# A change to a kernel

A Trainium2 kernel in Tile for eight cores. Each change is traced through the code before it is run; then its result is given, and at the end why.

## The inputs

From the reference program:

~~~python
D_MODEL = 2048
BATCH = 1
SEQ = 256
DEPTH = 1
GRID_W = 64
CTX_LEN = 256
RET_HEADS = 8
RET_DK = 128
RET_DV = 128
RET_CHUNK = 128
RET_W = RET_HEADS * RET_DV
MLA_HEADS = 8
MLA_Q_LORA = 512
MLA_KV_LORA = 256
MLA_NOPE = 128
MLA_ROPE = 64
MLA_DV = 128
MLA_W = MLA_HEADS * MLA_DV
Q_BLOCK = 128
MIX_W = RET_W + MLA_W
IN_SIZES = (RET_HEADS * RET_DK, RET_HEADS * RET_DK, RET_W, RET_W, MLA_Q_LORA, MLA_KV_LORA, MLA_ROPE)
IN_W = sum(IN_SIZES)
N_GROUPS = 4
EXPERTS_PER_GROUP = 8
TOP_K = 2
D_EXPERT = 512
ROPE_BASE = 10000.0
EPS = 1e-6
DEEPNORM_ALPHA = (2.0 * DEPTH) ** 0.25
DEEPNORM_BETA = (8.0 * DEPTH) ** -0.25
F32 = jnp.float32
kernel_name = 'hybrid_retention_mla_hmoe_diffusion_block'
~~~

The reference program's inputs, by name, type and shape, before any split over the cores:

~~~text
x: bfloat16 [1, 256, 2048]
c: bfloat16 [1, 2048]
ctx: bfloat16 [1, 256, 2048]
c_ctx: bfloat16 [2048]
w_ada: bfloat16 [1, 2048, 12288]
b_ada: bfloat16 [1, 12288]
w_in: bfloat16 [1, 2048, 4928]
ret_decay: bfloat16 [1, 2, 8]
ret_gn_w: bfloat16 [1, 1024]
mla_q_norm: bfloat16 [1, 512]
mla_kv_norm: bfloat16 [1, 256]
w_uq: bfloat16 [1, 512, 1536]
w_ukv: bfloat16 [1, 256, 2048]
w_o: bfloat16 [1, 2048, 2048]
ln1_w: bfloat16 [1, 2048]
ln1_b: bfloat16 [1, 2048]
router_group_w: bfloat16 [1, 2048, 4]
router_group_b: bfloat16 [1, 4]
router_expert_w: bfloat16 [1, 4, 2048, 8]
router_expert_b: bfloat16 [1, 4, 8]
expert_w_gate: bfloat16 [1, 4, 8, 2048, 512]
expert_w_up: bfloat16 [1, 4, 8, 2048, 512]
expert_w_down: bfloat16 [1, 4, 8, 512, 2048]
ln2_w: bfloat16 [1, 2048]
ln2_b: bfloat16 [1, 2048]
~~~

## The kernel

This version passes the check below. Parts that the changes do not touch are left out, as marked.

~~~python
import numpy as np
from concourse import mybir
from contextlib import ExitStack
import concourse.bass as bass
from concourse.kernels.custom_comms.mesh import (
    tile_mesh_allgather_device as allgather, tile_mesh_alltoall_device as alltoall)
G = [list(range(8))]
ALL = ("core_a", "core_b", "hbm")
BF, F16, F32 = mybir.dt.bfloat16, mybir.dt.float16, mybir.dt.float32
AF = mybir.ActivationFunctionType
OP = mybir.AluOpType
EPS = 1e-6
ALPHA = 2.0 ** 0.25
D = 2048
C = 64
RING = 20
RING2 = 6
FETCH = (5, 1, 6, 3, 48)
def input_shard_spec():
    ex = (None, ("core_a", "core_b"), "hbm", None, None)
    return {
        "expert_w_gate": ex, "expert_w_up": ex, "expert_w_down": ex,
        "w_uq": (None, None, ALL), "w_ukv": (None, None, ALL),
        "ret_decay": (None, None, ALL), "ret_gn_w": (None, ALL),
    }
# ... lines 26 to 28 left out
    def table(width):
        half = width // 2
        fr = 10000.0 ** (-np.arange(0, half, 2, dtype=np.float32) / half)
        cs, sn = [], []
        for p in (rows, cols):
            a = p[:, None].astype(np.float32) * fr[None].astype(np.float32)
            cs += [np.cos(a)]
            sn += [np.sin(a)]
        return np.concatenate(cs, 1), np.concatenate(sn, 1)
# ... lines 38 to 41 left out
def kernel(tc, ins, outs):
    nc = tc.nc
    V, A, P, T, S = nc.vector, nc.scalar, nc.gpsimd, nc.tensor, nc.sync
# ... lines 45 to 66 left out
    with ExitStack() as top:
# ... lines 68 to 74 left out
        def ps(dt=F32):
            return psp.tile([128, 512 if dt == F32 else 1024], dt, name="ps", tag="ps")
        def warm(n):
            for _ in range(n):
                w_ = ps()
                T.matmul(out=w_[:], lhsT=id16, rhs=k16[:, 0:512], start=True, stop=True)
        bulk = []
        def load(o, i, ahead=3, after=None):
            ins_ = S.dma_start(out=o, in_=i)
            if len(bulk) >= ahead:
                tc.add_manual_dep(ins_.ins, bulk[-ahead].ins.name, mybir.DependencyInfo(
                    mybir.DependencyClass.Sync, mybir.DependencyReason.DATA), reason="pace")
            if after is not None:
                tc.add_manual_dep(ins_.ins, after.ins.name, mybir.DependencyInfo(
                    mybir.DependencyClass.Sync, mybir.DependencyReason.DATA), reason="behind the exchange")
            bulk.append(ins_)
            return ins_
        def load_ada(pool, part):
            ts = []
            for hf in range(2):
                t = (pool.tile([128, 8, 256], BF, name="ada%d%d" % (part, hf), offset=4096 * (1 + 2 * part + hf)) if pool is pa
                     else wtile([128, 8, 256]))
                src = ins["w_ada"][0, :, bass.ds(pid * 256 + 2048 * part, 256)].rearrange("(p k) c -> p k c", p=128)
                load(t[:], src[:, 8 * hf:8 * hf + 8, :])
                ts.append(t)
            return ts
        xc = pa.tile([64, 2048], BF, name="xc", offset=0)
        cc = sb.tile([128, 2, 16], BF, name="cc")
        k16 = sb.tile([128, 512], F16, name="k16")
        sel = sb.tile([32, 15, 128], F16, name="csel")
        ropec = p1.tile([128, 2, 192], F32, name="ropec")
        brow = sb.tile([6, 256], BF, name="brow")
# ... lines 107 to 115 left out
        wlx = pa.tile([128, 16, 104], BF, name="wlx", offset=45056)
        load(wlx[:], i=ins["w_in"][0, :, bass.ds(pid * 104 + 4096, 104)].rearrange("(k p) c -> p k c", p=128))
        wlc = pa.tile([128, 16, 40], BF, name="wlc", offset=48384)
        load(wlc[:], ins["w_in"][0, :, bass.ds(pid * 40 + 4608, 40)].rearrange("(k p) c -> p k c", p=128))
        wuq = p1.tile([128, 4, 192], BF, name="wuq")
        load(wuq[:], ins["w_uq"][0].rearrange("(p k) c -> p k c", p=128))
        wukv = p1.tile([128, 2, 256], BF, name="wukv")
# ... lines 123 to 126 left out
        mhalf = sb.tile([128, 8], F32, name="mhalf")
        P.memset(mhalf[:], -0.5)
        dec = p1.tile([128, 2], BF, name="dec")
        P.dma_start(out=dec[:], in_=ins["ret_decay"].rearrange("a b c -> a (b c)").broadcast_to([128, 2]))
        nrm = p1.tile([128, 6], BF, name="nrm")
# ... lines 132 to 135 left out
        one16 = sb.tile([128, 128], F16, name="one16")
        P.memset(one16[:], 1.0)
        dmat = p1.tile([128, 512], F32, name="dmat")
        P.iota(dmat[:].rearrange("p (a b) -> p a b", a=2), pattern=[[-128, 2], [1, 256]], base=0, channel_multiplier=-1,
               allow_small_or_imprecise_dtypes=True)
        def rstd(o, var_eps, n):
            P.tensor_tensor(out=o, in0=var_eps, in1=mhalf[:o.shape[0], 0:n], op=OP.pow)
        KS = 128.0 ** -0.5
        dd, dm = [], []
        for sgn in (0, 1):
            a_ = p1.tile([128, 512], F32, name="dd%d" % sgn, tag="pe%d" % sgn)
            b_ = p1.tile([128, 512], F32, name="dm%d" % sgn)
            V.tensor_scalar(out=a_[:], in0=dmat[:], scalar1=0.0, scalar2=None, op0=OP.max if sgn == 0 else OP.min)
            V.tensor_scalar(out=b_[:], in0=dmat[:], scalar1=0.0, scalar2=KS, op0=OP.is_ge if sgn == 0 else OP.is_le, op1=OP.mult)
            dd.append(a_)
            dm.append(b_)
        lg = p1.tile([128, 6], F32, name="lg")
# ... lines 153 to 155 left out
        sc = pa.tile([128, 2, 16], F32, name="sc", offset=26784)
        sth = pa.tile([128, 2, 16], F32, name="sth", offset=26912)
        sh = sb.tile([128, 16, 2, 2], F16, name="sh")
        A.activation(out=sth[:], in_=cc[:], func=AF.Tanh, scale=0.5)
        st6 = pa.tile([64, 4, 6], F32, name="st6", offset=26624)
        for j in range(4):
            V.bn_stats(out=st6[:, j, :], in_=xc[:, 512 * j:512 * j + 512])
        mv = pa.tile([64, 4], F32, name="mv", offset=26752)
# ... lines 164 to 166 left out
        xn = pa.tile([64, 2048], F16, name="xn", offset=20480)
        xto = pa.tile([128, 16, 64], F16, name="xto", offset=24576)
        pt = ps(F16)
        for hf in range(2):
# ... lines 171 to 176 left out
            if hf:
                pin = V.tensor_copy(o_, pt[:, 512:1024])
            else:
                A.copy(out=o_, in_=pt[:, 0:512])
        xtg = pa.tile([128, 8, 16, 64], F16, name="xtg", offset=28672)
# ... lines 182 to 188 left out
        nlg = p1.tile([128, 4], F32, name="nlg")
        V.tensor_scalar(out=nlg[:, 0:1], in0=lg[:, 1:2], scalar1=-1.0, scalar2=None, op0=OP.mult)
        V.tensor_scalar(out=nlg[:, 2:4], in0=lg[:, 0:2], scalar1=256.0, scalar2=None, op0=OP.mult)
        dk = p1.tile([128, 4, 256], F32, name="dk")
# ... lines 193 to 195 left out
        dtmp = p1.tile([128, 512], F32, name="dtmp")
        A.activation(out=dkc, in_=dmat[:], func=AF.Exp, scale=lg[:, 0:1], bias=nlg[:, 2:3])
        A.activation(out=dtmp[:], in_=dmat[:], func=AF.Exp, scale=nlg[:, 0:1], bias=nlg[:, 3:4])
        id32 = sb.tile([128, 128], F32, name="id32")
        blk32 = sb.tile([128, 128], F32, name="blk32")
# ... lines 201 to 203 left out
        for h in range(2):
            T.matmul(out=pb_[:, 6 * h:6 * h + 6], lhsT=brow[:, 128 * h:128 * h + 128], rhs=id16[:6, :6], start=True, stop=True)
        bcol = sb.tile([128, 6, 2], F32, name="bcol")
        V.tensor_copy(bcol[:].rearrange("p j h -> p h j"), pb_[:, 0:12].rearrange("p (h j) -> p h j", h=2))
        def ada_mm(dst, ts, h, n):
            for k in range(16):
                T.matmul(out=dst, lhsT=ts[k // 8][:, k % 8, 128 * h:128 * h + 128],
                         rhs=sh[:, k, :, 0:n], start=k == 0, stop=k == 15)
        mo = pa.tile([128, 2, 2, 2], F32, name="mo", offset=27040)
# ... lines 213 to 222 left out
        modg = pa.tile([128, 8, 2, 2, 2], F32, name="modg", offset=50944)
# ... lines 224 to 234 left out
        xa = sb.tile([128, 512], F32, name="xa")
        A.activation(out=xa[:], in_=px[:], func=AF.Copy, scale=ALPHA)
        win = pa.tile([128, 16, 512], BF, name="win", offset=53248)
        def load_win(hf, after):
            for j in range(4):
                load(after=after, o=win[:, 8 * hf:8 * hf + 8, 128 * j:128 * j + 128],
                     i=ins["w_in"][0, 1024 * hf:1024 * hf + 1024, bass.ds(pid * 128 + 1024 * j, 128)].rearrange(
                         "(k p) c -> p k c", p=128))
        load_win(0, mo_in)
        xm = pa.tile([128, 16, 2, 256], F16, name="xm", offset=69632)
        eng = "VAVVAVPVVAVVAVPVVAVVAVPVVAVVAVPV"
        for k in range(16):
            for s in range(2):
# ... lines 248 to 251 left out
                if e_ == "A":
                    A.activation(out=o_, in_=i_, func=AF.Identity, bias=shf, scale=scl)
                else:
                    (V if e_ == "V" else P).tensor_scalar(out=o_, in0=i_, scalar1=scl, scalar2=shf, op0=OP.mult, op1=OP.add)
        rope = p1.tile([128, 2, 384], F32, name="rope")
        for th in range(2):
# ... lines 258 to 267 left out
        lat = pa.tile([128, 288], F16, name="lat", offset=49664)
# ... lines 269 to 277 left out
        lx = p1.tile([128, 2, 832], F16, name="lx", tag="lx")
        lc = p1.tile([128, 2, 320], F16, name="lc")
        cnk = p1.tile([128, 2048], F32, name="cnk", tag="t8a")
        cn = cnk[:, 0:1024].rearrange("p (a b) -> p a b", a=2)
        kn = cnk[:, 1024:2048].rearrange("p (a b) -> p a b", a=4)
        ckt = p1.tile([128, 2, 2048], F16, name="ckt", tag="t8b")
        cnt = ckt[:, :, 0:1024].rearrange("p l (a b) -> p l a b", a=4)
        knt = ckt[:, :, 1024:2048].rearrange("p l (a b) -> p l a b", a=2)
        qp = p1.tile([128, 2, 64], F32, name="qp")
        kp = p1.tile([128, 2, 64], F32, name="kp")
# ... lines 288 to 294 left out
        def do_rope(dst, src, th, n, nh, c0, s0):
            w = 4 * nh
            ct = rope[:, th, c0:c0 + w].unsqueeze(1).broadcast_to([128, n, w])
            t1 = p1.tile([128, 256], F32, name="rp1")
            t2 = p1.tile([128, 256], F32, name="rp2")
# ... lines 300 to 308 left out
        nrmf = p1.tile([128, 6], F32, name="nrmf")
# ... lines 310 to 318 left out
        def main_x(hf, th):
            for k in range(8 * hf, 8 * hf + 8):
                T.matmul(out=qkvg[th][:], lhsT=xm[:, k, 0, 128 * th:128 * th + 128], rhs=win[:, k, :],
                         start=k == 0, stop=k == 15)
        def main_c(hf, th):
            for k in range(8 * hf, 8 * hf + 8):
                T.matmul(out=kvc[th][:, 0:256], lhsT=xm[:, k, 1, 128 * th:128 * th + 128],
                         rhs=win[:, k, 128:384], start=k == 0, stop=k == 15)
# ... lines 327 to 330 left out
        def do_rope(dst, src, ct, st, n, w):
            t1 = p1.tile([128, 256], F32, name="rp1")
            t2 = p1.tile([128, 256], F32, name="rp2")
            t1v = t1[:, 0:n * w].rearrange("p (n w) -> p n w", n=n)
            t2v = t2[:, 0:n * w].rearrange("p (n w) -> p n w", n=n)
            V.tensor_tensor(out=t1v, in0=src, in1=ct, op=OP.mult)
            f = w // 4
            for a in range(2):
                v = [x.rearrange("p n (h a f) -> p n h a f", h=2, a=2) for x in (t2v, src, st)]
                for i in range(n) if n * 2 > 4 else [slice(0, n)]:
                    V.tensor_tensor(out=v[0][:, i, :, a, :], in0=v[1][:, i, :, 1 - a, :], in1=v[2][:, i, :, a, :], op=OP.mult)
            V.tensor_tensor(out=dst, in0=t1v, in1=t2v, op=OP.add)
        ss = p1.tile([128, 6], F32, name="ss")
        junk = p1.tile([128, 512], F32, name="junk", tag="pe1")
        junk2 = p1.tile([128, 512], F32, name="junk2", tag="pe0")
# ... lines 346 to 354 left out
        rs = p1.tile([128, 6], F32, name="rs")
        rstd(rs[:, 0:2], ss[:, 0:2], 2)
        kpc = p1.tile([128, 2, 64], F32, name="kpc")
# ... lines 358 to 361 left out
        for i in (0, 1, 4, 5, 2, 3):
            s_, n = srcs[i]
            if i in (0, 1, 4):
                V.tensor_scalar(out=cn[:, i] if i < 2 else kn[:, i - 2], in0=s_, scalar1=rs[:, i:i + 1], scalar2=None, op0=OP.mult)
            else:
                A.activation(out=kn[:, i - 2], in_=s_, func=AF.Copy, scale=rs[:, i:i + 1])
        pha.close()
        ring = phr.enter_context(tc.sbuf_pool(name="ring", bufs=1, reuse_waits="tile"))
        slot = [0]
        order = list(range(RING)) + list(range(8)) + [RING + i for i in range(RING2)]
        order += list(range(8, RING)) + (list(range(RING + RING2)) * 8)
        def wtile(shape):
            o = order[slot[0]]
            pool, o = (ring, o) if o < RING else (rings[0], o - RING)
            t = pool.tile(shape, BF, name="ew%d" % slot[0], offset=4096 * o)
            slot[0] += 1
            return t
        rings = []
        ada25 = [load_ada(ring, j) for j in (2, 3, 4)]
        wo = p1.tile([128, 2, 2048], BF, name="wo")
# ... lines 382 to 384 left out
        gnw = p1.tile([128, 128], BF, name="gnw")
        S.dma_start(out=gnw[:], in_=ins["ret_gn_w"].broadcast_to([128, 128]))
        lrow = p1.tile([4, 4, 512], BF, name="lrow")
        for i, nm in enumerate(("ln1_w", "ln1_b", "ln2_w", "ln2_b")):
            S.dma_start(out=lrow[:, i, :], in_=ins[nm][0].rearrange("(q c) -> q c", q=4))
        rb = sb.tile([32, 36], BF, name="rb")
        S.dma_start(out=rb[:, 0:4], in_=ins["router_group_b"][0:1, :].broadcast_to([32, 4]))
        S.dma_start(out=rb[:, 4:36], in_=ins["router_expert_b"].rearrange("o g e -> o (g e)").broadcast_to([32, 32]))
        rwg = sb.tile([128, 4, 4, 4], BF, name="rwg")
        rwe = sb.tile([128, 4, 4, 4, 8], BF, name="rwe")
# ... lines 395 to 398 left out
        def weights():
            for kind, e in (("gu", 0), ("gu", 1), ("d", 0), ("gu", 2), ("d", 1), ("d", 2), ("gu", 3), ("d", 3)):
                for gu, nm in enumerate(("expert_w_gate", "expert_w_up") if kind == "gu" else ()):
                    for c4 in range(4):
                        w = wtile([128, 4, 512])
                        load(w[:], ins[nm][0, 0, e, 512 * c4:512 * c4 + 512].rearrange("(k p) f -> p k f", p=128))
                        chunks[e, gu, c4] = w
                        yield
                for c4 in range(4 if kind == "d" else 0):
                    if e > 1:
                        w = wtile([128, 4, 512])
                        load(w[:], ins["expert_w_down"][0, 0, e, :, 512 * c4:512 * c4 + 512].rearrange("(k p) f -> p k f", p=128))
                    else:
                        w = wtile([128, 2048])
                        load(w[:], ins["expert_w_down"][0, 0, e, 128 * c4:128 * c4 + 128])
# ... lines 414 to 416 left out
        def fetch(n, after=None):
            i = len(bulk)
            for _, _ in zip(range(n), stream):
                pass
            if after is not None:
                tc.add_manual_dep(bulk[i].ins, after.ins.name, mybir.DependencyInfo(
                    mybir.DependencyClass.Sync, mybir.DependencyReason.DATA), reason="behind the exchange")
        fetch(FETCH[0])
        def mod_cols(j, ts):
            p_ = ps()
            for h in range(2):
                ada_mm(p_[:, 2 * h:2 * h + 2].unsqueeze(2), ts, h, 1)
            c_ = sb.tile([128, 2], F32, name="mc%d" % j)
            pv_ = p_[:, 0:4].rearrange("p (h l) -> p h l", h=2)
            V.tensor_tensor(out=c_[:], in0=pv_[:, :, 0], in1=bcol[:, j], op=OP.add)
            if j == 4:
                V.scalar_tensor_tensor(out=c_[:], in0=c_[:], scalar=1.0, in1=pv_[:, :, 1], op0=OP.add, op1=OP.add)
            else:
                V.tensor_tensor(out=c_[:], in0=c_[:], in1=pv_[:, :, 1], op=OP.add)
            return c_
        mrg = p1.tile([8, 4, 256], F32, name="mrg")
        def mod_rows(cols, name):
            n = len(cols)
            mrow = p1.tile([1, 1024], F32, name=name, tag="t8a")
            for i2 in range(0, n, 2):
                p_ = ps()
                for i in range(i2, min(n, i2 + 2)):
                    for h in range(2):
                        o0 = 256 * (i - i2) + 128 * h
                        T.transpose(out=p_[0:1, o0:o0 + 128], in_=cols[i][:, h:h + 1], identity=id32[:])
                w_ = 256 * min(2, n - i2)
                A.copy(out=mrow[:, 256 * i2:256 * i2 + w_], in_=p_[0:1, 0:w_])
            return mrow
        def spread(row, name):
            hl = p1.tile([8, 2, 256], F16, name="hl" + name)
            P.tensor_copy(hl[:, 0], row)
            P.tensor_tensor(out=hl[:, 1], in0=row, in1=hl[:, 0], op=OP.subtract)
            p_ = ps()
            for b in range(2):
                for l in range(2):
                    T.matmul(out=p_[:, 256 * b:256 * b + 256], lhsT=sel[0:8, 5 + b], rhs=hl[:, l], start=l == 0, stop=l == 1)
            t = sb.tile([128, 512], F32, name=name)
            A.copy(out=t[:], in_=p_[:])
            return t[:]
        def spread_ln(i):
            pw_ = ps()
            T.matmul(out=pw_[:], lhsT=sel[0:4, 4], rhs=lrow[:, i], start=True, stop=True)
            t = sb.tile([128, 512], BF, name="lnw%d" % i)
            A.copy(out=t[:], in_=pw_[:])
            lnw.append(t)
        lnw = []
        def split(dst, src, w):
            A.activation(out=dst[:, 0], in_=src, func=AF.Copy, scale=w)
            V.scalar_tensor_tensor(out=dst[:, 1], in0=src, scalar=w, in1=dst[:, 0], op0=OP.mult, op1=OP.subtract)
# ... lines 471 to 479 left out
        kpt = p1.tile([64, 512], F32, name="kpt")
# ... lines 481 to 498 left out
        qn = p1.tile([128, 256], F32, name="qn")
# ... lines 500 to 504 left out
        kno = p1.tile([128, 512], F32, name="kno")
# ... lines 506 to 512 left out
        qpt = p1.tile([64, 256], F32, name="qpt")
# ... lines 514 to 516 left out
        qk = p1.tile([128, 2, 2, 128], F16, name="qk")
        kc = p1.tile([128, 2, 128], F16, name="kc")
        vv = p1.tile([128, 4, 128], F16, name="vv")
        sg = p1.tile([128, 2, 128], F32, name="sg")
        tg = p1.tile([128, 2, 128], F32, name="tg")
        def rope_main(th):
            A.copy(out=vv[:, 2 + th, :], in_=qkvg[th][:, 256:384])
            A.activation(out=tg[:, th], in_=qkvg[th][:, 384:512], func=AF.Tanh, scale=0.5)
            do_rope(qk[:, th], qkvg[th][:, 0:256].rearrange("p (n w) -> p n w", n=2),
                    rope[:, th, 0:128].unsqueeze(1).broadcast_to([128, 2, 128]),
                    rope[:, th, 128:256].unsqueeze(1).broadcast_to([128, 2, 128]), 2, 128)
        rope_main(0)
        pp = p1.tile([128, 2, 512], F16, name="pp")
        SCL = 192.0 ** -0.5
        psc = [ps(), ps()]
        mxs, pes = [], []
        def scores(th):
            T.matmul(out=psc[th][:], lhsT=qn[:, 128 * th:128 * th + 128], rhs=kno[:], start=True, stop=False)
            T.matmul(out=psc[th][:], lhsT=qpt[:, 128 * th:128 * th + 128], rhs=kpt[:], start=False, stop=True)
            mx = p1.tile([128, 8], F32, name="mx", tag="mx%d" % th)
            V.tensor_reduce(out=mx[:, 0:1], in_=psc[th][:], axis=mybir.AxisListType.X, op=OP.max)
            V.tensor_scalar(out=mx[:, 1:2], in0=mx[:, 0:1], scalar1=-SCL, scalar2=None, op0=OP.mult)
            pe_ = p1.tile([128, 512], F32, name="pe_", tag="pe%d" % th)
            A.activation(out=pe_[:], in_=psc[th][:], func=AF.Exp, scale=SCL, bias=mx[:, 1:2], accum_out=mx[:, 2:3])
            mxs.append(mx)
            pes.append(pe_)
# ... lines 543 to 559 left out
        qkt = p1.tile([128, 768], F16, name="qkt")
        A.copy(out=qkt[:], in_=pq[:, 0:768])
        vm = p1.tile([128, 4, 128], F16, name="vm")
# ... lines 563 to 569 left out
        pt_s = p1.tile([128, 4, 256], F16, name="pt_s")
# ... lines 571 to 574 left out
        at = p1.tile([128, 4, 256], F16, name="at")
        for j2 in range(2):
            pa_ = ps()
            for j in range(2):
                T.matmul(out=pa_[:, 256 * j:256 * j + 256], lhsT=qkt[:, 256 + 128 * (2 * j2 + j):384 + 128 * (2 * j2 + j)],
                         rhs=qkt[:, 0:256], start=True, stop=True)
            V.tensor_tensor(out=at[:, 2 * j2:2 * j2 + 2].rearrange("p a b -> p (a b)"), in0=pa_[:],
                            in1=dk[:, 2 * j2:2 * j2 + 2].rearrange("p a b -> p (a b)"), op=OP.mult)
# ... lines 583 to 591 left out
        mixT = p1.tile([128, 2, 256], F16, name="mixT")
# ... lines 593 to 596 left out
        ret = p1.tile([128, 2, 128], F16, name="ret")
        m2 = p1.tile([128, 2, 4], F32, name="m2")
        on = p1.tile([128, 2, 128], F32, name="on")
        for th in range(2):
            s6 = p1.tile([128, 6], F32, name="s6", tag="s6%d" % th)
# ... lines 602 to 605 left out
        for th in range(2):
            V.scalar_tensor_tensor(out=on[:, th], in0=po[:, 128 * th:128 * th + 128], scalar=m2[:, th, 0:1], in1=sg[:, th],
                                   op0=OP.subtract, op1=OP.mult)
        for th in range(2):
            V.tensor_scalar(out=ret[:, th], in0=on[:, th], scalar1=m2[:, th, 3:4], scalar2=None, op0=OP.mult)
        mcols += [mod_cols(4, ada25[2]), mod_cols(5, ada25[3])]
        pr = ps(F16)
        for th in range(2):
            T.transpose(out=pr[:, 128 * th:128 * th + 128], in_=ret[:, th], identity=id16)
        V.tensor_copy(mixT[:, 0], pr[:, 0:256])
        mrow = mod_rows(mcols, "mrow")
        part = p1.tile([128, 4, 2, 512], F16, name="part")
        recv = p1.tile([128, 4, 2, 512], F16, name="recv", tag="t8b")
        g2b = sb.tile([128, 4, 512], F16, name="g2b")
        g2h = sb.tile([8, 256], F16, name="g2h")
        def spread_gate2(q):
            pg2 = ps()
            for b in range(2):
                T.matmul(out=pg2[:, 256 * b:256 * b + 256], lhsT=sel[0:8, 7 + 2 * q + b], rhs=g2h[:], start=True, stop=True)
            A.copy(out=g2b[:, q], in_=pg2[:])
        with tc.collective(replica_groups=G, shared_outs=[mrg[:], recv[:]], sems=5, stream="wo") as cc_:
            i1 = cc_.remote_dma_broadcast_einops(mrg[:].rearrange("r j c -> r (j c)"), mrow[:],
                                                 remote_sem=cc_.sems[0], repeat="R p f -> S (R p) f")
            i2 = []
            for n in range(4):
                for th in range(2):
                    pw = ps()
                    for j in range(2):
                        T.matmul(out=pw[:], lhsT=mixT[:, j, 128 * th:128 * th + 128], rhs=wo[:, j, 512 * n:512 * n + 512],
                                 start=j == 0, stop=j == 1)
                    if th % 2:
                        pin = A.copy(out=part[:, n, th], in_=pw[:])
                    else:
                        V.tensor_copy(part[:, n, th], pw[:])
                i2.append(cc_.remote_dma_broadcast_einops(recv[:, n], part[:, n], remote_sem=cc_.sems[1 + n],
                                                          rearrange="R (S tl) th c -> S (R tl) th c", sizes={"tl": 16}))
                if n == 0:
                    fetch(FETCH[1], pin)
            cc_.wait_inc(cc_.sems[0], i1, acquire=[mrg[:]])
            gate1 = spread(mrg[:, 0], "gate1")
            spread_ln(0)
            for i in range(1, 4):
                spread_ln(i)
            shift2, scale2 = spread(mrg[:, 1], "shift2"), spread(mrg[:, 2], "scale2")
            P.tensor_copy(g2h[:], mrg[:, 3])
            mix = ps()
            for n in range(4):
                cc_.wait_inc(cc_.sems[1 + n], i2[n], acquire=[recv[:, n]])
                for th in range(2):
                    T.matmul(out=mix[32 * n:32 * n + 32, :], lhsT=sumk[:, 32 * th:32 * th + 32], rhs=recv[:, n, th],
                             start=th == 0, stop=th == 1, skip_group_check=True, tile_position=(0, 32 * n))
        phb.close()
        p2 = ph2.enter_context(tc.sbuf_pool(name="p2", bufs=1, side=right, reuse_waits="tile"))
        rings.append(ph2.enter_context(tc.sbuf_pool(name="ring2", bufs=1, side=right, reuse_waits="tile")))
        fetch(FETCH[2], pin)
        rwf = p2.tile([128, 4, 4, 36], F32, name="rwf")
        V.tensor_copy(rwf[:, :, :, 0:4], rwg[:])
        for g in range(4):
            V.tensor_copy(rwf[:, :, :, 4 + 8 * g:12 + 8 * g], rwe[:, g])
        ida = p2.tile([128, 128], F32, name="ida")
        V.tensor_scalar(out=ida[:], in0=id32[:], scalar1=ALPHA, scalar2=None, op0=OP.mult)
        epsc = p2.tile([128, 1], F32, name="epsc")
        P.memset(epsc[:], EPS)
        def norm_stats(u, pieces=1, before=None):
            s6 = p2.tile([128, 2, 6], F32, name="ls6", tag="ls6")
            m = p2.tile([128, 8], F32, name="lm", tag="lm")
            w = 512 // pieces
            for i in range(pieces):
                if before:
                    before(i)
                V.bn_stats(out=s6[:, i], in_=u[:, w * i:w * i + w])
            V.bn_aggr(out=m[:, 0:2], in_=s6[:, 0:pieces])
            V.scalar_tensor_tensor(out=m[:, 1:2], in0=m[:, 0:1], scalar=m[:, 0:1], in1=m[:, 1:2], op0=OP.mult, op1=OP.add)
            pb = ps()
            T.matmul(out=pb[:, 0:2], lhsT=blk32[:], rhs=m[:, 0:2], start=True, stop=True)
            V.scalar_tensor_tensor(out=m[:, 5:6], in0=pb[:, 0:1], scalar=pb[:, 0:1], in1=epsc[:], op0=OP.mult, op1=OP.subtract)
            V.tensor_scalar(out=m[:, 2:3], in0=pb[:, 1:2], scalar1=m[:, 5:6], scalar2=None, op0=OP.subtract)
            rstd(m[:, 3:4], m[:, 2:3], 1)
            V.tensor_copy(m[:, 4:5], pb[:, 0:1])
            return m[:, 4:5], m[:, 3:4]
        def spread_all_gate2():
            for q in range(4):
                spread_gate2(q)
        def affine_norm(dst, u, w, b, between=None):
            mu, rs_ = norm_stats(u)
            if between:
                between()
            tmp = p2.tile([128, 512], F32, name="tmp", tag="tmp")
            V.scalar_tensor_tensor(out=tmp[:], in0=u, scalar=mu, in1=w, op0=OP.subtract, op1=OP.mult)
            V.scalar_tensor_tensor(out=dst, in0=tmp[:], scalar=rs_, in1=b, op0=OP.mult, op1=OP.add)
        u = p2.tile([128, 512], F32, name="u")
        h = p2.tile([128, 512], F32, name="h")
        V.tensor_tensor(out=u[:], in0=mix[:], in1=gate1, op=OP.mult)
        V.tensor_tensor(out=u[:], in0=u[:], in1=xa[:], op=OP.add)
        affine_norm(h[:], u[:], lnw[0][:], lnw[1][:], spread_all_gate2)
        t32 = p2.tile([128, 512], F32, name="t32")
        t16 = p2.tile([128, 512], F16, name="t16")
        affine_norm(t32[:], h[:], scale2, shift2)
        warm(4)
        t16i = V.tensor_copy(t16[:], t32[:])
        fetch(FETCH[3], t16i)
        tg_ = p2.tile([128, 4, 2, 512], F16, name="tgath", tag="q8a")
        allgather(tc, tg_[:].rearrange("p q h c -> p (q h) c"), t16[:], "R (a tl) c -> S (R tl) a c",
                  sizes={"tl": 16}, replica_groups=G, stream="tg")
        ptt = ps()
        for j in range(4):
            T.transpose(out=ptt[:, 128 * j:128 * j + 128], in_=t32[:].rearrange("p (f j) -> p j f", j=4)[:, j], identity=id32[:])
        warm(1)
        ttT = p2.tile([128, 4, 128], F32, name="ttT")
        A.copy(out=ttT[:].rearrange("p j q -> p (j q)"), in_=ptt[:])
        plg = ps()
        for q in range(4):
            for j in range(4):
                T.matmul(out=plg[:32, 0:36], lhsT=ttT[:, j, 32 * q:32 * q + 32],
                         rhs=rwf[:, q, j, :], start=q == 0 and j == 0, stop=q == 3 and j == 3)
        warm(18)
        lgt = p2.tile([32, 36], F32, name="lgt")
        V.tensor_tensor(out=lgt[:], in0=plg[:32, 0:36], in1=rb[:], op=OP.add)
        rt = p2.tile([32, 16], F32, name="rt")
        oh = p2.tile([32, 2, 4], F32, name="oh")
        em = p2.tile([32, 4, 8], F32, name="em")
        ex = p2.tile([32, 32], F32, name="ex")
        s2 = p2.tile([32, 32], F32, name="s2")
        gt = p2.tile([32, 32], F32, name="gt")
        emf = em[:].rearrange("p g e -> p (g e)")
        X = mybir.AxisListType.X
        V.tensor_reduce(out=rt[:, 0:1], in_=lgt[:, 0:4], axis=X, op=OP.max, negate=True)
        V.tensor_scalar(out=oh[:, 0], in0=lgt[:, 0:4], scalar1=rt[:, 0:1], scalar2=0.0, op0=OP.add, op1=OP.is_equal)
        A.activation(out=rt[:, 4:8], in_=lgt[:, 0:4], func=AF.Exp, bias=rt[:, 0:1], accum_out=rt[:, 1:2])
        V.tensor_scalar(out=oh[:, 1], in0=oh[:, 0], scalar1=-1.0, scalar2=1e30, op0=OP.add, op1=OP.mult)
        V.tensor_tensor(out=em[:], in0=lgt[:, 4:36].rearrange("p (g e) -> p g e", g=4),
                        in1=oh[:, 0].unsqueeze(2).broadcast_to([32, 4, 8]), op=OP.mult)
        V.tensor_tensor(out=em[:], in0=em[:], in1=oh[:, 1].unsqueeze(2).broadcast_to([32, 4, 8]), op=OP.add)
        V.max(out=rt[:, 8:16], in_=emf)
        V.tensor_scalar(out=ex[:], in0=emf, scalar1=rt[:, 8:9], scalar2=None, op0=OP.subtract)
        A.activation(out=ex[:], in_=ex[:], func=AF.Exp)
        V.tensor_scalar(out=s2[:], in0=emf, scalar1=rt[:, 9:10], scalar2=None, op0=OP.is_ge)
        V.scalar_tensor_tensor(out=s2[:], in0=ex[:], scalar=1.0, in1=s2[:], op0=OP.mult, op1=OP.mult, accum_out=rt[:, 2:3])
        V.tensor_tensor(out=rt[:, 2:3], in0=rt[:, 2:3], in1=rt[:, 1:2], op=OP.mult)
        V.reciprocal(out=rt[:, 3:4], in_=rt[:, 2:3])
        gti = V.tensor_scalar(out=gt[:], in0=s2[:], scalar1=rt[:, 3:4], scalar2=None, op0=OP.mult)
        fetch(FETCH[4], gti)
        gx = p2.tile([128, 2, 4], F32, name="gx")
        alltoall(tc, gx[:], gt[:], "R (th tl) (S e) -> S (R tl) th e", sizes={"th": 2, "e": 4}, replica_groups=G, stream="gx")
        zero = p2.tile([128, 512], F16, name="zero")
        P.memset(zero[:], 0.0)
        mk = p2.tile([128, 8], F16, name="mk")
        gxv = gx[:].rearrange("p a b -> p (a b)")
        V.tensor_scalar(out=mk[:], in0=gxv, scalar1=0.0, scalar2=None, op0=OP.is_gt)
        ppos = ps()
        T.matmul(out=ppos[:, 0:8], lhsT=tri16, rhs=mk[:], start=True, stop=False, skip_group_check=True)
        T.matmul(out=ppos[:, 4:8], lhsT=one16[:], rhs=mk[:, 0:4], start=False, stop=True, skip_group_check=True)
        pos = p2.tile([128, 8], F32, name="pos")
        for th in range(2):
            T.matmul(out=ppos[:, 8:12], lhsT=one16[:], rhs=mk[:, 4 * th:4 * th + 4], start=th == 0, stop=th == 1,
                     skip_group_check=True)
        V.tensor_scalar(out=pos[:], in0=mk[:], scalar1=-1024.0, scalar2=1024.0, op0=OP.mult, op1=OP.add)
        V.tensor_tensor(out=pos[:], in0=pos[:], in1=ppos[:, 0:8], op=OP.add)
        selt = p2.tile([128, 8, 64], F16, name="sel")
        selg = p2.tile([128, 8, 64], F16, name="selg")
        V.tensor_tensor(out=selt[:], in0=iota16.unsqueeze(1).broadcast_to([128, 8, 64]),
                        in1=pos[:].unsqueeze(2).broadcast_to([128, 8, 64]), op=OP.is_equal)
        V.tensor_tensor(out=selg[:], in0=selt[:], in1=gxv.unsqueeze(2).broadcast_to([128, 8, 64]), op=OP.mult)
        over = p2.tile([1, 1], mybir.dt.int32, name="over")
        V.tensor_reduce(out=over[:], in_=ppos[0:1, 8:12], axis=X, op=OP.max)
        tsel = p2.tile([128, 16, 256], F16, name="tsel", tag="q8b")
        tgv = tg_[:]
        for k2 in range(8):
            pg = ps()
            for k in range(2):
                for th in range(2):
                    T.matmul(out=pg[:, 256 * k:256 * k + 256], lhsT=tgv[:, k2 // 2, th, 128 * ((2 * k2 + k) % 4):128 * ((2 * k2 + k) % 4) + 128],
                             rhs=selt[:, 4 * th:4 * th + 4].rearrange("p a b -> p (a b)"), start=th == 0, stop=th == 1)
            o_ = tsel[:, 2 * k2:2 * k2 + 2].rearrange("p a b -> p (a b)")
            if k2 % 2:
                A.copy(out=o_, in_=pg[:])
            else:
                V.tensor_copy(o_, pg[:])
        psg = ps(F16)
        sgt = p2.tile([128, 2, 2, 128], F16, name="sgt")
        for pr_ in range(2):
            for th in range(2):
                T.transpose(out=psg[:, 256 * pr_ + 128 * th:256 * pr_ + 128 * th + 128],
                            in_=selg[:, 4 * th + 2 * pr_:4 * th + 2 * pr_ + 2].rearrange("p a b -> p (a b)"), identity=id16)
        V.tensor_copy(sgt[:].rearrange("p a b c -> p (a b c)"), psg[:, 0:512])
        ysel = p2.tile([128, 2, 2048], F16, name="ysel")
        ypart = p2.tile([128, 2, 4, 512], F16, name="ypart", tag="q8d")
        recv2 = p2.tile([128, 4, 2, 512], F16, name="recv2", tag="q8b")
        ypre = p2.tile([128, 4, 2, 512], F16, name="ypre")
        def down(e, n, hid, c0=0, w=512):
            py = ps()
            o64 = slice(64 * (e % 2), 64 * (e % 2) + 64)
            for ft in range(4):
                rhs = (chunks[e, 2, n][:, ft, c0:c0 + w] if e > 1 else
                       chunks[e, 2, ft][:, 512 * n + c0:512 * n + c0 + w])
                T.matmul(out=py[o64, 0:w], lhsT=hid[:, ft, :], rhs=rhs, start=ft == 0, stop=ft == 3)
            V.tensor_tensor(out=ysel[o64, e // 2, 512 * n + c0:512 * n + c0 + w], in0=py[o64, 0:w],
                            in1=g2b[o64, n, c0:c0 + w], op=OP.mult)
        hids = {}
        def gate_up(e):
            pgu = ps()
            T.matmul(out=pgu[:], lhsT=id16, rhs=zero[:], start=True, stop=False, skip_group_check=True)
            for gu in range(2):
                for c4 in range(4):
                    for ft in range(4):
                        for k in range(4 * c4, 4 * c4 + 4):
                            T.matmul(out=pgu[:, 256 * gu + 64 * ft:256 * gu + 64 * ft + 64],
                                     lhsT=chunks[e, gu, c4][:, k % 4, 128 * ft:128 * ft + 128],
                                     rhs=tsel[:, k, 64 * e:64 * e + 64], start=False, stop=k == 15, skip_group_check=True)
                if gu == 0:
                    th_ = p2.tile([128, 256], F32, name="th_", tag="th_")
                    A.activation(out=th_[:], in_=pgu[:, 0:256], func=AF.Tanh, scale=0.5)
            V.scalar_tensor_tensor(out=th_[:], in0=th_[:], scalar=1.0, in1=pgu[:, 0:256], op0=OP.add, op1=OP.mult)
            hid = p2.tile([128, 4, 64], F16, name="hid", tag="hid%d" % (e % 2))
            V.scalar_tensor_tensor(out=hid[:].rearrange("p a b -> p (a b)"), in0=th_[:], scalar=0.5,
                                   in1=pgu[:, 256:512], op0=OP.mult, op1=OP.mult)
            hids[e] = hid
        gate_up(0)
        gate_up(1)
        for n in range(4):
            down(0, n, hids[0])
        gate_up(2)
        for n in range(4):
            down(1, n, hids[1])
        tc.mark_branch_hint_location("fits", "LikelyTaken", engines=[mybir.EngineType.PE, mybir.EngineType.DVE,
                                                                    mybir.EngineType.Activation, mybir.EngineType.Pool])
        for n in range(4):
            for th in range(2):
                py = ps()
                T.matmul(out=py[:], lhsT=sgt[:, 0, th], rhs=ysel[:, 0, 512 * n:512 * n + 512], start=True, stop=True)
                A.copy(out=ypre[:, n, th], in_=py[:])
            down(2, n, hids[2])
        ET = mybir.EngineType
        flag = nc.values_load(over[:], engines=[ET.PE, ET.DVE, ET.Activation, ET.Pool], min_val=0, max_val=256,
                              skip_runtime_bounds_check_because="a count of tokens is at most 256")
        with tc.If(flag > C, label="fits"):
            wx = [p2.tile([128, 2, 2048], BF, name="wx")]
            fx = p2.tile([128, 4096], F16, name="fx", tag="q8d")
            hx = p2.tile([128, 4, 192], F16, name="hx", tag="ttT")
            sgx = p2.tile([128, 2, 2, 128], F16, name="sgx", tag="t32")
            yx = p2.tile([128, 2, 512], F16, name="yx", tag="u")
            thx = p2.tile([128, 384], F32, name="thx", tag="tmp")
            tx = fx[:, 0:3072].rearrange("p (k s) -> p k s", k=16)
            sx = fx[:, 3072:3456].rearrange("p (t s) -> p t s", t=2)
            sxg = fx[:, 3456:3840].rearrange("p (t s) -> p t s", t=2)
            post = pos[:].rearrange("p (t e) -> p e t", t=2)
            gxt = gxv.rearrange("p (t e) -> p e t", t=2)
            V.tensor_scalar(out=pos[:], in0=pos[:], scalar1=-float(C), scalar2=None, op0=OP.add)
            nx = [0]
            def fetchx(shape, src):
                w = wx[0][:, nx[0] % 2].rearrange("p (a b) -> p a b", a=shape[0])
                nx[0] += 1
                P.dma_start(out=w, in_=src)
                return w
            for e in range(4):
                for j in range(3):
                    V.tensor_tensor(out=sx[:, :, 64 * j:64 * j + 64], in0=iota16.unsqueeze(1).broadcast_to([128, 2, 64]),
                                    in1=post[:, e].unsqueeze(2).broadcast_to([128, 2, 64]), op=OP.is_equal)
                    V.tensor_scalar(out=post[:, e], in0=post[:, e], scalar1=-64.0, scalar2=None, op0=OP.add)
                V.tensor_tensor(out=sxg, in0=sx, in1=gxt[:, e].unsqueeze(2).broadcast_to([128, 2, 192]), op=OP.mult)
                pz = ps(F16)
                for th in range(2):
                    T.transpose(out=pz[:, 128 * th:128 * th + 128], in_=sxg[:, th, 0:128], identity=id16)
                    T.transpose(out=pz[0:64, 256 + 128 * th:384 + 128 * th], in_=sxg[:, th, 128:192], identity=id16)
                V.tensor_copy(sgx[:, 0].rearrange("p t s -> p (t s)"), pz[:, 0:256])
                V.tensor_copy(sgx[0:64, 1].rearrange("p t s -> p (t s)"), pz[0:64, 256:512])
                for k in range(16):
                    pg = ps()
                    for th in range(2):
                        T.matmul(out=pg[:, 0:192], lhsT=tgv[:, k // 4, th, 128 * (k % 4):128 * (k % 4) + 128],
                                 rhs=sx[:, th], start=th == 0, stop=th == 1)
                    A.copy(out=tx[:, k], in_=pg[:, 0:192])
                for f2 in range(2):
                    pgx = [ps(), ps()]
                    for gu, nm in enumerate(("expert_w_gate", "expert_w_up")):
                        for ft in (2 * f2, 2 * f2 + 1):
                            w = fetchx([16, 128], ins[nm][0, 0, e, :, 128 * ft:128 * ft + 128].rearrange(
                                "(k p) f -> p k f", p=128))
                            for k in range(16):
                                T.matmul(out=pgx[gu][:, 192 * (ft % 2):192 * (ft % 2) + 192], lhsT=w[:, k], rhs=tx[:, k],
                                         start=k == 0, stop=k == 15)
                    A.activation(out=thx[:], in_=pgx[0][:, 0:384], func=AF.Tanh, scale=0.5)
                    V.scalar_tensor_tensor(out=thx[:], in0=thx[:], scalar=1.0, in1=pgx[0][:, 0:384], op0=OP.add, op1=OP.mult)
                    V.scalar_tensor_tensor(out=hx[:, 2 * f2:2 * f2 + 2].rearrange("p a s -> p (a s)"), in0=thx[:], scalar=0.5,
                                           in1=pgx[1][:, 0:384], op0=OP.mult, op1=OP.mult)
                for n in range(4):
                    w = fetchx([4, 512], ins["expert_w_down"][0, 0, e, :, 512 * n:512 * n + 512].rearrange(
                        "(k p) f -> p k f", p=128))
                    for g, m in ((0, 128), (1, 64)):
                        py = ps()
                        for ft in range(4):
                            T.matmul(out=py[0:m, :], lhsT=hx[:, ft, 128 * g:128 * g + m], rhs=w[:, ft], start=ft == 0, stop=ft == 3)
                        V.tensor_tensor(out=yx[0:m, g], in0=py[0:m, :], in1=g2b[0:m, n], op=OP.mult)
                    for th in range(2):
                        py = ps()
                        for g, m in ((0, 128), (1, 64)):
                            T.matmul(out=py[:], lhsT=sgx[0:m, g, th], rhs=yx[0:m, g], start=g == 0, stop=g == 1)
                        V.tensor_tensor(out=ypre[:, n, th], in0=py[:], in1=ypre[:, n, th], op=OP.add)
        gate_up(3)
        hid = hids[3]
        acc = ps()
        T.matmul(out=acc[:], lhsT=ida[:], rhs=h[:], start=True, stop=False, skip_group_check=True)
        pieces = ((0, 0, 512), (1, 0, 512), (2, 0, 512), (3, 0, 256), (3, 256, 256))
        ob = p2.tile([128, 512], BF, name="ob")
        og = p2.tile([128, 4, 2, 512], BF, name="og", tag="q8a")
        ogv = og[:].rearrange("p q h c -> p (q h) c")
        with tc.collective(replica_groups=G, shared_outs=[recv2[:]], sems=5, stream="y") as cc_:
            incs = []
            def combine(i):
                n, c0, w = pieces[i]
                cs = slice(c0, c0 + w)
                for th in range(2):
                    py = ps()
                    T.matmul(out=py[:, 0:w], lhsT=sgt[:, 1, th], rhs=ysel[:, 1, 512 * n + c0:512 * n + c0 + w],
                             start=True, stop=True)
                    if th and i < 2:
                        yt = p2.tile([128, 512], F16, name="yt", tag="yt")
                        A.copy(out=yt[:], in_=py[:])
                        P.tensor_tensor(out=ypart[:, th, n], in0=yt[:], in1=ypre[:, n, th], op=OP.add)
                    else:
                        V.tensor_tensor(out=ypart[:, th, n, cs], in0=py[:, 0:w], in1=ypre[:, n, th, cs], op=OP.add)
                incs.append(cc_.remote_dma_broadcast_einops(recv2[:, n, :, cs], ypart[:, :, n, cs], remote_sem=cc_.sems[i],
                                                            rearrange="R (S tl) th c -> S (R tl) th c", sizes={"tl": 16}))
            def ysum(i):
                n, c0, w = pieces[i]
                cs = slice(c0, c0 + w)
                cc_.wait_inc(cc_.sems[i], incs[i], acquire=[recv2[:, n, :, cs]])
                for th in range(2):
                    T.matmul(out=acc[32 * n:32 * n + 32, cs], lhsT=sumk[:, 32 * th:32 * th + 32],
                             rhs=recv2[:, n, th, cs], start=False, stop=th == 1, skip_group_check=True,
                             tile_position=(0, 32 * n))
            down(3, 0, hid)
            for i in range(5):
                if i < 4:
                    n, c0, w = pieces[i + 1]
                    down(3, n, hid, c0, w)
                combine(i)
            for i in range(3):
                ysum(i)
            mu, rs_ = norm_stats(acc[:], 2, lambda i: ysum(3 + i))
        tmp = p2.tile([128, 512], F32, name="tmp", tag="tmp")
        with tc.collective(replica_groups=G, shared_outs=[og[:]], sems=2, stream="og") as cc_:
            incs = []
            for hf in range(2):
                cs = slice(256 * hf, 256 * hf + 256)
                V.scalar_tensor_tensor(out=tmp[:, cs], in0=acc[:, cs], scalar=mu, in1=lnw[2][:, cs], op0=OP.subtract, op1=OP.mult)
            for hf in range(2):
                cs = slice(256 * hf, 256 * hf + 256)
                V.scalar_tensor_tensor(out=ob[:, cs], in0=tmp[:, cs], scalar=rs_, in1=lnw[3][:, cs], op0=OP.mult, op1=OP.add)
                incs.append(cc_.remote_dma_broadcast_einops(ogv[:, :, cs], ob[:, cs], remote_sem=cc_.sems[hf],
                                                            repeat="R (a tl) c -> S (R tl) a c", sizes={"tl": 16}))
            for hf in range(2):
                cs = slice(256 * hf, 256 * hf + 256)
                cc_.wait_inc(cc_.sems[hf], incs[hf], acquire=[og[:, :, :, cs]])
                for th in range(2):
                    (S if th else A).dma_start(
                        out=out[0, 128 * th:128 * th + 128, :].rearrange("p (q c) -> p q c", q=4)[:, :, cs],
                        in_=og[:, :, th, cs])
        for st in (ph2, phr):
            st.close()
~~~

## The check

Each version is built for the chip and then run in the instruction-level simulator with its race detector on. The run must end, and the outputs must be finite and agree with the reference within bounds. A version can fail by a data race, a semaphore race, a deadlock, NaN or inf, wrong values, a read of memory that it has not written, or a refusal by the build. The simulator fills memory that was never written with NaN and refuses most reads of bytes that still belong to an earlier tile. Tile gives a tile its slot at its first write; tiles of one tag take their slots in the order in which the code first writes them, while other ready work may be reordered; a deadlock over slots is found when the kernel is built. The race detector takes semaphore waits and drains, with what follows from them, as order. Queue order serves between TensorE's matmuls and transposes, except in the row-tile case below; on another engine it does not order a compute instruction's write after an earlier compute instruction's read, whatever the distance. It also counts as data races, when nothing orders them, two engines on one PSUM bank and 32-partition quadrant, reads included; two matmuls from different row tiles of one tiling mode into one bank and quadrant; and two Pool instructions in which different Q7 cores both read or both write the same 16 partitions, the cores being counted from each operand's start partition. A wait on an engine's compute instruction covers its earlier compute instructions. Most reads of SBUF or PSUM bytes last written under another tensor's name are refused, padding included.

## Change 1, to the kernel above

~~~diff
--- before.py
+++ after.py
@@ -807,6 +807,7 @@
             T.matmul(out=pgu[:], lhsT=id16, rhs=zero[:], start=True, stop=False, skip_group_check=True)
             for gu in range(2):
                 for c4 in range(4):
+                    warm(2 if e == 3 else 0)
                     for ft in range(4):
                         for k in range(4 * c4, 4 * c4 + 4):
                             T.matmul(out=pgu[:, 256 * gu + 64 * ft:256 * gu + 64 * ft + 64],
@@ -901,10 +902,10 @@
                         for g, m in ((0, 128), (1, 64)):
                             T.matmul(out=py[:], lhsT=sgx[0:m, g, th], rhs=yx[0:m, g], start=g == 0, stop=g == 1)
                         V.tensor_tensor(out=ypre[:, n, th], in0=py[:], in1=ypre[:, n, th], op=OP.add)
+        acc = ps()
+        T.matmul(out=acc[:], lhsT=ida[:], rhs=h[:], start=True, stop=False, skip_group_check=True)
         gate_up(3)
         hid = hids[3]
-        acc = ps()
-        T.matmul(out=acc[:], lhsT=ida[:], rhs=h[:], start=True, stop=False, skip_group_check=True)
         pieces = ((0, 0, 512), (1, 0, 512), (2, 0, 512), (3, 0, 256), (3, 256, 256))
         ob = p2.tile([128, 512], BF, name="ob")
         og = p2.tile([128, 4, 2, 512], BF, name="og", tag="q8a")
~~~

### Trace

1. Hunk by hunk.
   - Hunk 1 puts `warm(2 if e == 3 else 0)` at the head of the `c4` loop in `gate_up`. It touches tag `ps` of pool `psp`, reads `id16` and `k16[:, 0:512]`, and adds PE matmuls.
   - Hunk 2 moves `acc = ps()` and its matmul (`ida`, `h`, `start=True, stop=False`) from after `gate_up(3)` to before it. It touches one PSUM bank and reads of `ida` and `h`.

2. Trips of the new call. For `e` = 0, 1, 2 the argument is 0 and `range(0)` does nothing. For `e` = 3 there are 2 `gu` × 4 `c4` = 8 calls of 2, so 16 tiles and 16 matmuls. The first pair comes after the zero matmul into `pgu`. A middle pair (`gu` 1, `c4` 0) follows the Tanh in program order. The last pair precedes k = 12..15 of the up half.

3. Operands of the added matmuls. `id16` and `k16` are fp16 SBUF operands with 128 partitions. The output is [128, 512] fp32, which is 2048 bytes, one bank. `k16` is allocated from `sb`, and `warm(4)`, `warm(1)` and `warm(18)` read the same bytes after phase one has closed. Later readers such as the `T.transpose` with `identity=id16` also precede this point. The operands are written and legal.

4. Could a warm matmul's `start=True` clear the has_written bits of `pgu` in mid-sum? The Trainium skill's PSUM page says `first_mm` clears the 2 KiB bank containing the output, and only that bank. `pgu` is live from the zero matmul until the last `scalar_tensor_tensor`, so no `w_` tile can hold its bank. The k = 0..15 sums of each 64-column block keep their bits. `acc` is likewise in a bank of its own.

5. Could slots run out or form a cycle? During `gate_up(3)` the long-lived tiles are now `acc` and `pgu`, plus one `w_` at a time at minimum, making 3. Each `w_` has a single accessor, its matmul, so it is released without another engine. The pool's `bufs` is in left-out lines. Printed code bounds it only in part: `pgx = [ps(), ps()]` holds two, and `psc` holds two.

6. Must a slot be taken strictly in rotation, so that the wrap meets the held `pgu`? The original tail answers this: `acc` stays live while 5 `down` tiles, 10 `combine` tiles and the `pb` tile pass, 16 in all. The 2 MiB PSUM offers only 8 banks, so strict rotation would have met `acc` there. Held tiles are therefore skipped, and the 16 warm tiles can circulate in the remaining slots.

7. First-write order of the tag is now `acc`, `pgu`, 16 × `w_`, then `down(3, 0)`. Does `acc`'s first write depend on anything later? It needs `h` (written by the first `affine_norm`) and `ida`, both finished before routing. `pgu` needs `zero` and `id16`; its other inputs are the weight chunks and `tsel`. The weight loads wait on ring slots released by earlier experts, never on `acc`. No edge points backwards.

8. Scope of the moved lines. They stand at the same eight-space level as `gate_up(3)`, outside `with tc.If`, so `acc` is written on both paths. Inside the branch, `yx` has tag `u`, `sgx` has `t32`, `hx` has `ttT`, and `fx` has `q8d`; none overlays `h` or `ida`. `h` has no later writer.

9. Does `acc` survive the longer wait? Its bits are set over four quadrants and 512 columns by the moved matmul. Nobody else writes that bank until `ysum`, whose `start=False` matmuls add to quadrants 32n. Each contracts 128 rows at row position 0, so no different row tile enters. The value begins at ALPHA·h as formerly.

10. Bank conflicts with other engines. `A.activation` reads `pgu[:, 0:256]` while the up half goes to columns 256..511 of the same bank; Tile's bank-level dependencies order that pair, and the warm pair between them lies elsewhere. A `w_` taking a bank last read by VectorE or ScalarE waits on that tile's release. After a `w_`, the next writer is again PE in queue order, and a reader waiting on that later matmul covers the warm one.

11. SBUF use does not change: neither hunk allocates there. Semaphores of stream `y` are untouched, and `acc` had already been started before that collective.

12. Weighing. The riskiest new access is the run of 16 warm tiles while both `acc` and `pgu` are held. It closes on `w_`'s single accessor and on the original tail passing 16 tiles beside `acc`. The unseen `bufs` leaves a little doubt about a slot deadlock. No fault was found, so the forecast is a pass with unchanged values.

Verdict before the run: it passes the check (chance of passing: 93 in 100).

### Result

The version passed the check.

## Why change 1 passed

A near version deadlocked:

~~~text
concourse.bass_interp.DeadlockException: Deadlock detected!
Tile ps_1953 (needed by I-1938, BassTileConditionalBlock from kernel.py::844) is waiting for a slot of tag 'ps' (without tag= or offset=, a tile's tag is its name) of pool 'ps' (bufs=8); only 1 of that tag's slots is held (by ps_1930), but this control-flow block can't start until as many are free as its body uses.
If the tiles on a line above must be live at the same time, raise bufs= for their tag or give some of them another tag.
Core 0, ins I-3179, InstMatmult from kernel.py::807 deadlocked waiting for instruction I-1938, BassTileConditionalBlock from kernel.py::844 to start in instruction I-3179
[cut]
~~~

From that version to this one:

~~~diff
--- before.py
+++ after.py
@@ -837,6 +837,4 @@
                 A.copy(out=ypre[:, n, th], in_=py[:])
             down(2, n, hids[2])
-        acc = ps()
-        T.matmul(out=acc[:], lhsT=ida[:], rhs=h[:], start=True, stop=False, skip_group_check=True)
         ET = mybir.EngineType
         flag = nc.values_load(over[:], engines=[ET.PE, ET.DVE, ET.Activation, ET.Pool], min_val=0, max_val=256,
@@ -905,4 +903,6 @@
                             T.matmul(out=py[:], lhsT=sgx[0:m, g, th], rhs=yx[0:m, g], start=g == 0, stop=g == 1)
                         V.tensor_tensor(out=ypre[:, n, th], in0=py[:], in1=ypre[:, n, th], op=OP.add)
+        acc = ps()
+        T.matmul(out=acc[:], lhsT=ida[:], rhs=h[:], start=True, stop=False, skip_group_check=True)
         gate_up(3)
         hid = hids[3]
~~~

The place where this could most easily break is where `acc = ps()` stands relative to `with tc.If(flag > C, label="fits")`. `acc` is written by the `ida`/`h` matmul and keeps its slot until `norm_stats(acc[:], 2, ...)` and the final reads by `tmp`.

The near version wrote it before the branch. Its message says the pool has `bufs=8`, that one slot is held by `ps_1930` (likely `acc`), and that the block "can't start until as many are free as its body uses". The body draws many `ps` tiles (`pz`, `pg`, `pgx`, `py`), evidently enough to need all 8 slots. The `InstMatmult` that waits for the block is likely the zero matmul that opens `gate_up(3)`. `acc` is freed only by work after the branch, and that work waits for the branch: a cycle.

Here both `acc` lines follow the branch body, at the outer level, so `acc` takes its slot once the block has given its slots back. Every earlier `ps` tile, `ppos` included, has its last reader before the branch. In `gate_up(3)` only `acc` and `pgu` are long-lived; each warm tile has one matmul as its sole accessor and falls free.

The deciding rule on a block's slots comes from the message.

On a chip. No chip run of this version is shown, and a pass in the simulator leaves that open.

The trace in hindsight. Step 8 came nearest to the decider: it places the moved lines outside `with tc.If`, but uses that only for "written on both paths" and tag overlays, and never asks how many `ps` slots the branch needs free. Steps 5 and 6 close the change's own slot risk. Their counts hold: 16 warm tiles, and 5 + 10 + 1 = 16 tiles passing beside `acc` in the original tail.

Step 5 left `bufs` open as an unprinted value; the message gives 8, so two long-lived tiles leave 6 slots. The pass settles the slot doubt of step 12. Step 3 relies on the left-out definition of `id16`, and step 7 partly on the left-out lines of `weights`.

To carry over. When a change moves the first write of a long-lived PSUM tile near a `tc.If`, check that the tile does not hold across the block a slot that its body needs, because, as the message puts it, the block can't start until as many slots of the tag are free as its body uses.
